# A change to a kernel

A Trainium2 kernel in raw Bass. Each change is traced through the code before it is run; then its result is given, and at the end why.

## The inputs

From the reference program:

~~~python
D_MODEL = 1024
BATCH = 1
SEQ = 256
DEPTH = 2
RET_HEADS = 4
RET_HEAD_DIM = D_MODEL // 8
D_RET = RET_HEADS * RET_HEAD_DIM
RET_CHUNK = 128
ROPE_BASE = 10000.0
POOL_WINDOWS = (2, 4, 8, 16)
POOL_GROUPS = 4
POOL_GROUP_DIM = D_MODEL // 8
D_POOL = POOL_GROUPS * POOL_GROUP_DIM
POOL_OUT_GROUP_DIM = D_MODEL // POOL_GROUPS
D_CONV = D_MODEL // 2
CONV_WIDTH = 31
D_FF = 2816
N_BRANCHES = 3
EPS = 1e-6
D_IN = 4 * D_RET + D_POOL + 2 * D_CONV + N_BRANCHES * D_MODEL
kernel_name = "hybrid_retention_pool_conformer_macaron"
_drawn_inputs = setup_inputs
def setup_inputs(seed: int = 0) -> dict:
    key = jax.random.key(seed)
    ks = jax.random.split(key, 24)
    f32 = jnp.float32
    L, D = DEPTH, D_MODEL
    def nrm(k, shape, scale):
        return jax.random.normal(k, shape, f32) * scale
    def gain(k, shape):
        return 1.0 + 0.05 * jax.random.normal(k, shape, f32)
    return {
        "x": jax.random.normal(ks[0], (BATCH, SEQ, D), f32),
        "positions": jnp.broadcast_to(jnp.arange(SEQ, dtype=jnp.int32)[None, :], (BATCH, SEQ)),
        "norm_ffn1": gain(ks[1], (L, D)),
        "w_ffn1_in": nrm(ks[2], (L, D, 2 * D_FF), D ** -0.5),
        "w_ffn1_out": nrm(ks[3], (L, D_FF, D), D_FF ** -0.5),
        "norm_mix": gain(ks[4], (L, D)),
        "w_in": nrm(ks[5], (L, D, D_IN), D ** -0.5),
        "gate_bias": nrm(ks[6], (L, N_BRANCHES * D), 0.02),
        "w_ret_out": nrm(ks[7], (L, D_RET, D), D_RET ** -0.5),
        "w_pool": nrm(ks[8], (L, POOL_GROUPS, POOL_GROUP_DIM, POOL_OUT_GROUP_DIM), POOL_GROUP_DIM ** -0.5),
        "pool_scale": gain(ks[9], (L, D)),
        "conv_w": nrm(ks[10], (L, CONV_WIDTH, D_CONV), CONV_WIDTH ** -0.5),
        "conv_b": nrm(ks[11], (L, D_CONV), 0.02),
        "conv_ln_g": gain(ks[12], (L, D_CONV)),
        "conv_ln_b": nrm(ks[13], (L, D_CONV), 0.02),
        "w_conv_out": nrm(ks[14], (L, D_CONV, D), D_CONV ** -0.5),
        "w_out": nrm(ks[15], (L, D, D), D ** -0.5),
        "norm_ffn2": gain(ks[16], (L, D)),
        "w_ffn2_in": nrm(ks[17], (L, D, 2 * D_FF), D ** -0.5),
        "w_ffn2_out": nrm(ks[18], (L, D_FF, D), D_FF ** -0.5),
        "norm_final": gain(ks[19], (D,)),
    }
def setup_inputs(seed=0):
    import zlib
    import numpy as np
    out = dict(_drawn_inputs(seed))
    spreads = {}
    factors = {'gate_bias': 8.0, 'conv_b': 3.251, 'conv_ln_b': 7.02}
    for name, (base, spread) in spreads.items():
        noise = np.random.default_rng([zlib.crc32(name.encode()), seed]).standard_normal(out[name].shape)
        drawn = base * np.exp(spread * noise) if base else spread * noise
        out[name] = __import__('jax').numpy.asarray(drawn.astype(out[name].dtype))
    for name, factor in factors.items():
        out[name] = (out[name] * factor).astype(out[name].dtype)
    return out
~~~

## The kernel

This version passes the check below. Parts that the changes do not touch are left out, as marked.

~~~python
from contextlib import ExitStack
import concourse.bass as bass
import numpy as np
from concourse import mybir
ALU = mybir.AluOpType
ACT = mybir.ActivationFunctionType
F32 = mybir.dt.float32
F32R = mybir.dt.float32r
BF16 = mybir.dt.bfloat16
I32 = mybir.dt.int32
U8 = mybir.dt.uint8
U16 = mybir.dt.uint16
P = 128
L = 2
D = 1024
S = 256
T = S // P
KT = D // P
F = 2816
FT = F // P
FB = F // 256
HEADS, DH = 4, 128
GROUPS = 4
CH = 4
TAPS = 31
PAD = TAPS - 1
NB = 512
EPS = 1e-6
ROPE_BASE = 10000.0
WINDOWS = (2, 4, 8, 16)
OUT_CHUNKS = [list(range(4)), [4, 5]] + [list(range(k, k + 4)) for k in range(6, FT, 4)]
FFN_CHUNKS = FB + len(OUT_CHUNKS)
MIX = FFN_CHUNKS
(M_A, M_B, M_Q, M_K, M_V, M_G, M_P, M_GATE_POOL, _, M_POOL, M_GATE_RET, _, M_RET, M_GATE_CONV, _,
 M_CONV, M_OUT, _) = range(MIX, MIX + 18)
FFN2 = MIX + 18
CHUNKS = FFN2 + FFN_CHUNKS
HALVES = 2 * CHUNKS
ALL_HALVES = L * HALVES
# ... lines 40 to 45 stand in the diff
              M_GATE_CONV + 1: 12}
POOLED, RET, CONV = 0, 1, 2
GATE_OF = {POOLED: 1, RET: 0, CONV: 2}
M_GATE = [M_GATE_POOL, M_GATE_RET, M_GATE_CONV]
M_BRANCH = [M_POOL, M_RET, M_CONV]
RAWS = 7
HIGHS = 5
FIRST = 4
QUARTERS = 4 * FIRST
HALF_SIZE = dict.fromkeys(range(CHUNKS), 2048)
HALF_SIZE[FB + 1] = HALF_SIZE[FFN2 + FB + 1] = 1024
HALF_SIZE[M_POOL] = 512
IN_BANK = {g: g % 2 for g in range(FB)}
IN_BANK |= {FFN2 + b: b % 2 for b in range(FB)}
IN_BANK |= {g: (g - MIX) % 2 for g in range(MIX, M_POOL)}
IN_BANK |= {M_GATE_RET: 1, M_GATE_RET + 1: 0, M_GATE_CONV: 1, M_GATE_CONV + 1: 0}
def out_bank(n):
    return 1 - n
PAR_GAIN = {0: 0, 1: KT, 3: 2 * KT}
PAR_CONV_W = 3 * KT
PAR_CONV_B = PAR_CONV_W + CH * TAPS
PAR_LN_G = PAR_CONV_B + CH
PAR_LN_B = PAR_LN_G + CH
PARAMS = PAR_LN_B + CH
TWO_PI_PARTS = []
_rest = 2 * np.pi
for _ in range(3):
    _e = 2.0 ** (np.floor(np.log2(_rest)) - 7)
    TWO_PI_PARTS.append(float(np.floor(_rest / _e) * _e))
    _rest -= TWO_PI_PARTS[-1]
TWO_PI_PARTS.append(float(np.float32(_rest)))
ANGLES_READY = 1 + T + 2 + len(TWO_PI_PARTS) + 1
ROUND = 1.5 * 2.0 ** 23
PI_BELOW = 3.1415925
NORM_AT = {0: 0, 1: 1, 3: 2}
SEAM = {key: i for i, key in enumerate([(0, 1), (0, 3), (1, 0), (1, 1), (1, 3)])}
ADDS_BEFORE = {0: CHUNKS - 1, 1: MIX - 1, 3: FFN2 - 1}
def trunk(nc, x_in, positions, weights_in, gate_bias, pool_scale, norm_final, params, ident_in,
          inv_freq_in, decay_in, band_in, first_in, out):
    with ExitStack() as ctx:
        def sb(name, shape, dt=F32):
            return ctx.enter_context(nc.sbuf_tensor(name, shape, dt))
        def sem(name):
            return ctx.enter_context(nc.semaphore(name))
        x = sb("x", [P, T, D])
        operands_at = nc.sbuf_base
        xT_hi = sb("xT_hi", [P, KT, S], F32R)
        xT_lo = sb("xT_lo", [P, KT, S], F32R)
# ... lines 94 to 153 left out
        ua = place("ua", [P, T, NB])
        ub = place("ub", [P, T, NB])
        qk = place("qk", [P, 2, T, NB])
        v = place("v", [P, T, NB])
        g_silu = place("g_silu", [P, T, NB])
        pin = place("pin", [P, T, NB])
# ... lines 160 to 181 left out
        acc = ctx.enter_context(nc.psum_tensor("acc", [P, T, 2, NB], F32))
        tr = ctx.enter_context(nc.psum_tensor("tr", [P, 2, NB], F32))
        ret = ctx.enter_context(nc.psum_tensor("ret", [P, T, NB], F32))
# ... lines 185 to 190 left out
        first_landed = [sem(f"first_landed{i}") for i in range(QUARTERS)]
# ... lines 192 to 198 left out
        first_x_hi = sem("first_x_hi")
# ... lines 200 to 216 left out
        silu_ready = sem("silu_ready")
        meansq_ready = sem("meansq_ready")
        eps_added = sem("eps_added")
        rs_ready = sem("rs_ready")
        pow_done = sem("pow_done")
        u_ready = sem("u_ready")
        u_split = sem("u_split")
        u_turned = [sem(f"u_turned{t}") for t in range(T)]
        u_whole = sem("u_whole")
        pad_zero = sem("pad_zero")
        conv_step = sem("conv_step")
        rot_step = sem("rot_step")
        rot_ready = sem("rot_ready")
        qk_split = sem("qk_split")
        qk_turned = [sem(f"qk_turned{t}") for t in range(T)]
        qk_whole = sem("qk_whole")
        ret_split = sem("ret_split")
        ret_turned = [sem(f"ret_turned{t}") for t in range(T)]
        ret_whole = sem("ret_whole")
        ret_lo_ready = sem("ret_lo_ready")
        inner_done = sem("inner_done")
        head_sumsq_ready = sem("head_sumsq_ready")
        head_meansq_ready = sem("head_meansq_ready")
        head_eps_added = sem("head_eps_added")
        head_rs_ready = sem("head_rs_ready")
        ret_ready = sem("ret_ready")
        side_hi_ready = sem("side_hi_ready")
        conv_lo_ready = sem("conv_lo_ready")
        yn_split = sem("yn_split")
        yn_turned = [sem(f"yn_turned{t}") for t in range(T)]
        yn_joined = sem("yn_joined")
        conv_active = sem("conv_active")
        gate_ready = sem("gate_ready")
        merged_ret = sem("merged_ret")
        merged_all = sem("merged_all")
        merged_split = sem("merged_split")
        merged_turned = [sem(f"merged_turned{c}") for c in (0, 1)]
        merged_joined = sem("merged_joined")
        merged_lo_ready = sem("merged_lo_ready")
        ln_stats_ready = sem("ln_stats_ready")
        ln_mean_ready = sem("ln_mean_ready")
        ln_var_ready = sem("ln_var_ready")
        ln_rstd_ready = sem("ln_rstd_ready")
        ln_shift_ready = sem("ln_shift_ready")
        constants_set = sem("constants_set")
        setup_dve = sem("setup_dve")
        setup_act = sem("setup_act")
        end_meansq_ready = sem("end_meansq_ready")
        end_summed = sem("end_summed")
        end_eps_added = sem("end_eps_added")
        end_totalled = sem("end_totalled")
        end_rs_ready = sem("end_rs_ready")
        end_weighted = sem("end_weighted")
        end_added = sem("end_added")
        end_parted = sem("end_parted")
        out_ready = [sem(f"out_ready{n}") for n in (0, 1)]
        PRODUCT = {}
        USE_OF_BANK = {}
        TURN = {}
        uses = [[0, 0] for _ in range(T)]
        def gain(l, norm, k):
            return par[:, l, PAR_GAIN[norm] + k:PAR_GAIN[norm] + k + 1]
        def piece(l, norm, t, c):
            return 4 * SEAM[l, norm] + 2 * t + c
        def moved(l, t, c):
            return 3 * l + 2 * t + c - 1
        def tokens(t):
            return slice(t * P, (t + 1) * P)
        def columns(n):
            return slice(n * NB, (n + 1) * NB)
        def bank(name):
            return tr[:, TURN[name] % 2, :]
        def first_x(k):
            return first[:, KT + k * STEP:KT + k * STEP + S]
        def first_weights(i):
            if i < KT:
                return first[:, KT + i * STEP + S:KT + (i + 1) * STEP]
            return raw[:, i // 4, columns(i % 4)]
        def first_gain(k):
            return first[:, k:k + 1]
        def splits(hf):
            return hf - FIRST + 1
        def loads(hf):
            return hf // RAWS + (hf % RAWS >= FIRST)
        def size(hf):
            return HALF_SIZE[hf // 2 % CHUNKS]
        def wait_half_used(e, hf):
            l, g, second = hf // HALVES, hf // 2 % CHUNKS, hf % 2
            if g == M_POOL:
                e.wait_ge(mm_done, PRODUCT[l, g, 1, second])
            elif second:
                e.wait_ge(mm_done, PRODUCT[l, g, 1, 1 if (l, g, 1, 1) in PRODUCT else 0])
            else:
                e.wait_ge(front_used, l * (CHUNKS - 1) + g + (g < M_POOL))
        def wait_product(e, l, g, t, n=0):
            e.wait_ge(mm_done, PRODUCT[l, g, t, n])
        def wait_acc_taken(e, l, g, t, n=0):
            b, before = USE_OF_BANK[l, g, t, n]
# ... lines 315 to 319 left out
        def load_step(e, k):
            a, b = (KT + k * STEP if k else 0), KT + (k + 1) * STEP
            e.dma_start(first[:, a:b], first_in[P * a:P * b].rearrange("(p n) -> p n", p=P)
                        ).then_inc(first_landed[k], 16)
        block = ctx.enter_context(nc.Block())
        @block.tensor
        def _(pe):
            def done(mm, key):
                mm.then_inc(mm_done, 1)
                PRODUCT[key] = len(PRODUCT) + 1
            def wait_acc_free(l, g, t, n, b):
                before = uses[t][b]
                USE_OF_BANK[l, g, t, n] = b, before
                uses[t][b] += 1
                pe.wait_ge(taken[t][b], before)
            def wait_tr_free(name):
                k = len(TURN)
                TURN[name] = k
                pe.wait_ge(tr_taken[k % 2], k // 2)
            def product(o, lhs, rhs, first, last):
                (a_hi, a_lo), (b_hi, b_lo) = lhs, rhs
                nc.tensor.matmul(o, a_hi, b_hi, start=first, stop=False)
                nc.tensor.matmul(o, a_hi, b_lo, start=False, stop=False)
                return nc.tensor.matmul(o, a_lo, b_hi, start=False, stop=last)
            def weights(hf, a, n):
                s = slice(a, a + n)
                return w_hi[:, hf % HIGHS, s], w_lo[:, hf % RAWS, s]
            def xT(k, t):
                return xT_hi[:, k, tokens(t)], xT_lo[:, k, tokens(t)]
            def in_block(l, g, t, norm=None, mid={}):
                b = IN_BANK[g]
                wait_acc_free(l, g, t, 0, b)
                for k in range(KT):
                    hf = l * HALVES + 2 * g + k // 4
                    if t == 0 and k % 4 == 0:
                        pe.wait_ge(lo_split, splits(hf))
                    if norm is not None and k % 4 == 0:
                        pe.wait_ge(x_lo_ready, piece(l, norm, t, k // 4) + 1)
                    mm = product(acc[:, t, b, :], xT(k, t), weights(hf, k % 4 * NB, NB),
                                 k == 0, k == KT - 1)
                    if t == 1 and k == 3:
                        mm.then_inc(front_used, 1)
                    if k == KT - 1:
                        done(mm, (l, g, t, 0))
                    if k in mid:
                        mid[k]()
            def first_blocks():
                for g in (0, 1):
                    b = IN_BANK[g]
                    for t in range(T):
# ... lines 370 to 377 stand in the diff
                                             start=k == 0, stop=False)
                        if g == 0:
                            pe.wait_ge(first_x_lo, k + 1)
                        for t in range(T):
                            nc.tensor.matmul(acc[:, t, b, :], xT_lo[:, k, tokens(t)], w_high,
                                             start=False, stop=False)
                        pe.wait_ge(first_lo, KT * g + k + 1)
                        for t in range(T):
                            mm = nc.tensor.matmul(acc[:, t, b, :], xT_hi[:, k, tokens(t)], w_low,
                                                  start=False, stop=k == KT - 1)
                            if k == KT - 1:
                                done(mm, (0, g, t, 0))
                        if k == 3:
                            mm.then_inc(front_used, 1)
            def two_blocks(l, g, norm):
                in_block(l, g, 0, norm)
                in_block(l, g + 1, 0)
                in_block(l, g, 1, norm)
                in_block(l, g + 1, 1)
            def wide(l, g, use, t, lhs, ks, first, last, mid={}):
                m = len(ks) // 2
                for n in (0, 1):
                    b = out_bank(n)
                    closed = last or (l, g, t, n) == (L - 1, CHUNKS - 2, 1, 1)
                    if first:
                        wait_acc_free(l, use, t, n, b)
                    for i, k in enumerate(ks):
                        hf = l * HALVES + 2 * g + i // m
                        if t == 0 and n == 0 and i % m == 0:
                            pe.wait_ge(lo_split, splits(hf))
                        mm = product(acc[:, t, b, :], lhs(k, t),
                                     weights(hf, i % m * D + n * NB, NB),
                                     first and i == 0, closed and i == len(ks) - 1)
                        if t == 1 and n == 1 and i == m - 1:
                            mm.then_inc(front_used, 1)
                        if i == len(ks) - 1 and (last or t == n == 1):
                            done(mm, (l, g, t, n if last else 0))
                        if (n, i) in mid:
                            mid[n, i]()
            def transpose4(name, sources):
                wait_tr_free(name)
                for i, s in enumerate(sources):
                    mm = nc.tensor.transpose(bank(name)[:, i * P:(i + 1) * P], s, ident)
                mm.then_inc(tr_full, 1)
            def turn_merged(l):
                pe.wait_ge(merged_all, l * 4 + 1)
# ... lines 424 to 460 left out
            def last_products(l, g, ks):
                m = len(ks) // 2
                for i, k in enumerate(ks):
                    hf = l * HALVES + 2 * g + i // m
                    mm = product(acc[:, 1, out_bank(0), :], hT(k, 1), weights(hf, i % m * D, NB),
                                 False, i == len(ks) - 1)
                done(mm, (l, g, 1, 0))
                for part in (0, 1):
                    for i, k in enumerate(ks):
                        hf = l * HALVES + 2 * g + i // m
                        mm = product(ret[:, part, 0:256], hT(k, 1),
                                     weights(hf, i % m * D + NB + part * 256, 256),
                                     i == 0, i == len(ks) - 1)
                    done(mm, (l, g, 1, 1 + part))
            def side(k, t):
                return sideT_hi[:, k, tokens(t)], sideT_lo[:, k, tokens(t)]
            def pooled(l, i):
# ... lines 478 to 483 left out
                for c in (0, 1):
# ... lines 485 to 490 left out
                    mm = nc.tensor.matmul(o[:, 0:reach], pin[:, 0, s], band[:, grp, 0:reach],
                                          start=False, stop=True, skip_group_check=True)
                mm.then_inc(tr_full, 1)
# ... lines 494 to 501 left out
            def inner(l, hd):
# ... lines 503 to 506 left out
                nc.tensor.matmul(ret[:, 0, s], st[:, hd % 2, 0:P], v[:, 0, s],
                                 start=True, stop=True)
                nc.tensor.matmul(ret[:, 1, s], st[:, hd % 2, P:S], v[:, 0, s],
                                 start=True, stop=False)
                nc.tensor.matmul(ret[:, 1, s], st[:, hd % 2, S:S + P], v[:, 1, s],
                                 start=False, stop=True).then_inc(inner_done, 1)
            def pool_product(l):
                for t in range(T):
                    for n in (0, 1):
# ... lines 516 to 521 left out
                        for grp in (2 * n, 2 * n + 1):
                            c = (grp - 2 * n) * 256
                            mm = product(acc[:, t, b, c:c + 256], side(grp, t),
                                         weights(hf, c, 256), True, True)
                        done(mm, (l, M_POOL, t, n))
            def mixer(l):
                two_blocks(l, M_A, 1)
                in_block(l, M_Q, 0)
                in_block(l, M_Q, 1)
                in_block(l, M_K, 0)
                in_block(l, M_K, 1)
                in_block(l, M_V, 0)
                in_block(l, M_V, 1)
                in_block(l, M_G, 0)
                in_block(l, M_G, 1)
                in_block(l, M_P, 0)
                in_block(l, M_P, 1, mid={3: lambda: scores(l, 0), 5: lambda: scores(l, 1)})
                in_block(l, M_GATE_POOL, 0, mid={3: lambda: inner(l, 0), 4: lambda: inner(l, 1),
                                                 5: lambda: pooled(l, 0),
                                                 7: lambda: pooled(l, 1)})
                in_block(l, M_GATE_POOL, 1, mid={3: lambda: scores(l, 2), 5: lambda: scores(l, 3)})
                in_block(l, M_GATE_POOL + 1, 0, mid={3: lambda: inner(l, 2),
                                                     5: lambda: inner(l, 3)})
                in_block(l, M_GATE_POOL + 1, 1)
                pool_product(l)
                in_block(l, M_GATE_RET, 0)
                in_block(l, M_GATE_RET, 1)
                in_block(l, M_GATE_RET + 1, 0)
                in_block(l, M_GATE_RET + 1, 1)
                for t in range(T):
                    pe.wait_ge(ret_lo_ready, l * T + t + 1)
                    wide(l, M_RET, M_RET, t, side, range(4), True, True)
                in_block(l, M_GATE_CONV, 0)
                in_block(l, M_GATE_CONV, 1, mid={4: lambda: turn_y(l, 0), 5: lambda: turn_y(l, 1)})
                in_block(l, M_GATE_CONV + 1, 0)
                in_block(l, M_GATE_CONV + 1, 1)
                pe.wait_ge(conv_lo_ready, l * T + 1)
                wide(l, M_CONV, M_CONV, 0, side, range(4), True, True)
                pe.wait_ge(conv_lo_ready, l * T + 2)
                wide(l, M_CONV, M_CONV, 1, side, range(4), True, True,
                     {(0, 1): lambda: turn_merged(l)})
                wait_tr_taken(pe, ("m", l))
                wide(l, M_OUT, M_OUT, 0, xT, range(4), True, False)
                pe.wait_ge(merged_lo_ready, moved(l, 0, 1) + 1)
                wide(l, M_OUT + 1, M_OUT, 0, xT, range(4, 8), False, True)
                for c in (0, 1):
                    pe.wait_ge(merged_lo_ready, moved(l, 1, c) + 1)
                    wide(l, M_OUT + c, M_OUT, 1, xT, range(4 * c, 4 * c + 4), c == 0, c == 1)
            def keep_busy(n):
                one = nc.const_aps.tensor(1.0, (P, 1), BF16)
                for _ in range(n):
                    nc.tensor.matmul(ret[:, 0, :], one.broadcast_to([P, P]),
                                     one.broadcast_to([P, NB]), start=True, stop=True)
            keep_busy(9)
            for l in range(L):
                ffn(l, 0, (l, 1))
                mixer(l)
                ffn(l, 1, (l + 1, 0) if l + 1 < L else None)
        @block.sync
        def _(sp):
            def turn_h(l, f, b):
                at = (2 * l + f) * FB + b
                sp.wait_ge(h_split, T * (at + 1))
                sp.wait_ge(h_whole, at)
                sp.dma_start_transpose(hT_planes[:].rearrange("p a (g n) -> p (a g) n", n=P),
                                       h_planes[:].rearrange("p a k t n -> p (a k t n)")
                                       ).then_inc(h_turned, 16)
            def turn_x(l, norm, t, c):
                at = piece(l, norm, t, c)
                sp.wait_ge(x_split, at + 1)
                if at > 1:
                    sp.wait_ge(x_joined, at - 1)
                sp.dma_start_transpose(xT_planes[c][:].rearrange("p a (g n) -> p (a g) n", n=P),
                                       x_planes[c].rearrange("p a k n -> p (a k n)")
                                       ).then_inc(x_turned[c], 16)
            def turn_u(l, t):
                sp.wait_ge(u_split, l * T + t + 1)
                sp.dma_start_transpose(qkT_planes[:, t].rearrange("p a h n -> p (a h) n"),
                                       qk_planes[:, t].rearrange("p a h n -> p (a h n)")
                                       ).then_inc(u_turned[t], 16)
            def turn_qk(l, i, t):
                at = 2 * T * l + T * i + t
                sp.wait_ge(qk_split, at + 1)
                if at >= T:
                    sp.wait_ge(qk_whole, at - T + 1)
                sp.dma_start_transpose(qkT_planes[:, t].rearrange("p a h n -> p (a h) n"),
                                       qk_planes[:, t].rearrange("p a h n -> p (a h n)")
                                       ).then_inc(qk_turned[t], 16)
            def turn_merged(l, t, c):
                sp.wait_ge(merged_split, moved(l, t, c) + 1)
                if t == c == 1:
                    sp.wait_ge(merged_joined, moved(l, 0, 1) + 1)
                sp.dma_start_transpose(retT_planes[:, c].rearrange("p a h n -> p (a h) n"),
                                       ret_planes[:, c].rearrange("p a h n -> p (a h n)")
                                       ).then_inc(merged_turned[c], 16)
            def turn_yn(l, t):
                sp.wait_ge(yn_split, l * T + t + 1)
                sp.dma_start_transpose(retT_planes[:, t].rearrange("p a h n -> p (a h) n"),
                                       ret_planes[:, t].rearrange("p a h n -> p (a h n)")
                                       ).then_inc(yn_turned[t], 16)
            def turn_ret(l, t):
                sp.wait_ge(ret_split, l * T + t + 1)
                sp.dma_start_transpose(retT_planes[:, t].rearrange("p a h n -> p (a h) n"),
                                       ret_planes[:, t].rearrange("p a h n -> p (a h n)")
# ... lines 626 to 632 stand in the diff
                sp.dma_start(raw[:, i // 4, s], half_in(i // 4)[:, s]
                             ).then_inc(first_landed[i], 16)
            def load_x(t):
                sp.dma_start(x[:, t, :], x_in.rearrange("a (t p) d -> p (a t) d", p=P)[:, t, :]
                             ).then_inc(x_landed[t], 16)
            load_x(0)
            for hf in range(FIRST, ALL_HALVES):
                if hf == FIRST + 2:
                    load_x(1)
                if hf >= RAWS:
                    wait_half_used(sp, hf - RAWS)
                n = size(hf)
                sp.dma_start(raw[:, hf % RAWS, 0:n], half_in(hf)[:, 0:n]
                             ).then_inc(raw_landed[hf % RAWS], 16)
                if hf % HALVES == 2 * FFN2:
                    turn_merged(hf // HALVES, 0, 1)
                    turn_merged(hf // HALVES, 1, 0)
                if hf % HALVES == 2 * FFN2 + 1:
                    turn_merged(hf // HALVES, 1, 1)
                for at, norm in ((0, 0), (MIX, 1), (FFN2, 3)):
                    if (hf // HALVES, norm) in SEAM:
                        for ahead, t, c in ((2, 0, 0), (2, 0, 1), (3, 1, 0), (3, 1, 1)):
                            if hf % HALVES == 2 * at + ahead:
                                turn_x(hf // HALVES, norm, t, c)
                l, g = hf // HALVES, (hf % HALVES - RAWS - 1) // 2
                for f in (0, 1):
                    if hf % 2 == 0 and f * FFN2 <= g < f * FFN2 + FB:
                        turn_h(l, f, g - f * FFN2)
                for t in range(T):
                    if hf % HALVES == 2 * M_B + t + RAWS:
                        turn_u(l, t)
                    if hf % HALVES == 2 * M_K + RAWS:
                        turn_qk(l, 0, t)
                    if hf % HALVES == 2 * M_V + RAWS:
                        turn_qk(l, 1, t)
                    if hf % HALVES == 2 * M_POOL + 1 + RAWS:
                        turn_ret(l, t)
                    if hf % HALVES == 2 * M_GATE_CONV + 1 + RAWS:
                        turn_yn(l, t)
            for t in range(T):
                sp.wait_ge(out_ready[1], t + 1)
                sp.dma_start(out.rearrange("a (t p) d -> p (a t) d", p=P)[:, t, columns(1)],
                             weighted[:, t, columns(1)]).then_inc(stored, 16)
            sp.wait_ge(stored, 16 * 2 * T)
# ... lines 677 to 682 stand in the diff
                n = size(hf)
                act.wait_ge(raw_landed[hf % RAWS], 16 * loads(hf))
                if hf // 2 % CHUNKS == M_POOL:
                    act.wait_ge(pool_scaled, 2 * (hf // HALVES) + hf % 2 + 1)
                if hf >= HIGHS:
                    wait_half_used(act, hf - HIGHS)
                nc.scalar.copy(w_hi[:, hf % HIGHS, 0:n], raw[:, hf % RAWS, 0:n]
                               ).then_inc(hi_split, 1)
            def cast_first(i):
                hf, s = i // 4, columns(i % 4)
                act.wait_ge(first_landed[i], 16)
                nc.scalar.copy(w_hi[:, hf, s], first_weights(i)).then_inc(first_hi, 1)
            def first_x_high(k):
                act.wait_ge(first_landed[k], 16)
                nc.scalar.activation(xT_hi[:, k, :], first_x(k), ACT.Copy, scale=first_gain(k)
                                     ).then_inc(x_hi_ready, 1)
            def wait_x(l, norm, t, c):
                if l == 0 and norm == 0:
                    act.wait_ge(x_landed[t], 16)
                elif norm == 0:
                    wait_acc_taken(act, l - 1, FFN2 + FB, t, c)
                else:
                    wait_acc_taken(act, l, FB if norm == 1 else M_OUT, t, c)
            def split_x(l, norm, t, c):
                wait_x(l, norm, t, c)
                act.wait_ge(x_turned[c], 16 * (piece(l, norm, t, c) // 2))
                nc.scalar.copy(x_planes[c],
                               x[:, t, columns(c)].bitcast(U16)
                               .rearrange("p (k n a) -> p a k n", k=4, a=2)).then_inc(x_split, 1)
            def x_high(l, norm, t, c):
                act.wait_ge(x_joined, piece(l, norm, t, c) + 1)
                for i in range(4):
                    k = 4 * c + i
                    nc.scalar.activation(xT_hi[:, k, tokens(t)], x_whole[:, i, :],
                                         ACT.Copy, scale=gain(l, norm, k)
                                         ).then_inc(x_hi_ready, 1)
            def square(l, norm, t):
                for c in (0, 1):
                    wait_x(l, norm, t, c)
                at = l * 6 + 2 * NORM_AT[norm] + t
                if at:
                    act.wait_ge(meansq_ready, at)
                nc.scalar.activation(squares[:], x[:, t, :], ACT.Square, scale=D ** -0.5,
                                     accum_out=meansq[:, t:t + 1]).then_inc(meansq_ready, 1)
            def split_h(l, f, b, t):
                at = (2 * l + f) * FB + b
# ... lines 729 to 866 left out
            def head_squares(l, t):
                act.wait_ge(inner_done, l * HEADS + HEADS)
                for hd in range(HEADS):
                    s = slice(hd * P, (hd + 1) * P)
                    nc.scalar.activation(squares[:, t * NB + hd * P:t * NB + (hd + 1) * P],
                                         ret[:, t, s], ACT.Square,
# ... lines 873 to 917 left out
            def mixer(l):
# ... lines 919 to 967 left out
                gate_tanh(l, POOLED, 1, 0)
                cast(ahead(M_POOL))
                gate_tanh(l, POOLED, 1, 1)
                cast(ahead(M_POOL) + 1)
                cast(ahead(M_GATE_RET))
                split_ret(l, 0)
                split_ret(l, 1)
                cast(ahead(M_GATE_RET) + 1)
                gate_tanh(l, RET, 0, 0)
                for t in range(T):
                    ret_out(l, t)
                    ret_high(l, t)
                cast(ahead(M_GATE_RET + 1))
                gate_tanh(l, RET, 0, 1)
                cast(ahead(M_GATE_RET + 1) + 1)
                gate_tanh(l, RET, 1, 0)
                cast(ahead(M_RET))
                gate_tanh(l, RET, 1, 1)
                cast(ahead(M_RET) + 1)
                cast(ahead(M_GATE_CONV))
                cast(ahead(M_GATE_CONV) + 1)
                cast(ahead(M_GATE_CONV + 1))
                ln_apply(l, 0)
                split_yn(l, 0)
                ln_apply(l, 1)
                split_yn(l, 1)
                gate_tanh(l, CONV, 0, 0)
                gate_tanh(l, CONV, 0, 1)
                conv_silu(l, 0)
                conv_high(l, 0)
                conv_silu(l, 1)
                conv_high(l, 1)
                gate_tanh(l, CONV, 1, 0)
                cast(ahead(M_GATE_CONV + 1) + 1)
                gate_tanh(l, CONV, 1, 1)
                cast(ahead(M_CONV))
                merged_high(l, 0, 0)
                split_merged(l, 0, 1)
                split_merged(l, 1, 0)
                cast(ahead(M_CONV) + 1)
                merged_high(l, 0, 1)
                split_merged(l, 1, 1)
                cast(ahead(M_OUT))
                merged_high(l, 1, 0)
                merged_high(l, 1, 1)
# ... lines 1013 to 1019 stand in the diff
            square(0, 0, 0)
            cast(FIRST)
            for l in range(L):
                ffn(l, 0, (l, 1))
                if l == 0:
                    act.wait_ge(setup_dve, ANGLES_READY)
                    nc.scalar.activation(sin[:, :, 0, :], cos[:], ACT.Sin).then_inc(setup_act, 1)
                    nc.scalar.activation(sin[:, :, 1, :], cos[:], ACT.Sin, scale=0.5
                                         ).then_inc(setup_act, 1)
                mixer(l)
                ffn(l, 1, (l + 1, 0) if l + 1 < L else None)
            def last_square(t, s, slot):
                nc.scalar.activation(squares[:, s], x[:, t, s], ACT.Square, scale=D ** -0.5,
                                     accum_out=end_meansq[:, slot, t:t + 1]
                                     ).then_inc(end_meansq_ready, 1)
            def store(t):
                act.wait_ge(end_rs_ready, t + 1)
                act.wait_ge(end_weighted, 2 * t + 1)
                nc.scalar.activation(weighted[:, t, columns(0)], weighted[:, t, columns(0)],
                                     ACT.Copy, scale=end_rs[:, t:t + 1]).then_inc(out_ready[0], 1)
                act.wait_ge(out_ready[0], t + 1)
                act.dma_start(out.rearrange("a (t p) d -> p (a t) d", p=P)[:, t, columns(0)],
                              weighted[:, t, columns(0)]).then_inc(stored, 16)
            for n in (0, 1):
                wait_acc_taken(act, L - 1, FFN2 + FB, 0, n)
                last_square(0, columns(n), n)
            store(0)
            wait_acc_taken(act, L - 1, FFN2 + FB, 1, 0)
            last_square(1, columns(0), 0)
            act.wait_ge(end_added, 2)
            last_square(1, slice(NB, NB + 256), 1)
            store(1)
        @block.vector
        def _(dve):
            for i, value in enumerate((-0.5, EPS, 0.5, 1.0 / DH)):
                nc.vector.memset(small[:, i:i + 1], value).then_inc(constants_set, 1)
            x_high_count = [0]
            def sub(hf):
                if hf >= ALL_HALVES:
                    return
                n = size(hf)
                dve.wait_ge(hi_split, splits(hf))
                nc.vector.tensor_tensor(w_lo[:, hf % RAWS, 0:n], raw[:, hf % RAWS, 0:n],
                                        w_hi[:, hf % HIGHS, 0:n].bitcast(F32),
                                        ALU.subtract).then_inc(lo_split, 1)
            def sub_first(i):
                hf, s = i // 4, columns(i % 4)
                dve.wait_ge(first_hi, i + 1)
# ... lines 1068 to 1078 stand in the diff
                nc.vector.scalar_tensor_tensor(xT_lo[:, k, :], first_x(k), first_gain(k),
                                               xT_hi[:, k, :].bitcast(F32), ALU.mult, ALU.subtract
                                               ).then_inc(first_x_lo, 1)
            def add_x(l, g, use, t, n, half):
                wait_product(dve, l, g, t, n)
                xs = x[:, t, columns(n)]
                b = USE_OF_BANK[l, use, t, n][0]
                nc.vector.scalar_tensor_tensor(xs, acc[:, t, b, :], 0.5 if half else 1.0, xs,
                                               ALU.mult, ALU.add).then_inc(taken[t][b], 1)
            def add_next(l, norm, t, n):
                if l == 0 and norm == 0:
                    return
                if norm == 0:
                    add_x(l - 1, CHUNKS - 1, FFN2 + FB, t, n, True)
                elif norm == 1:
                    add_x(l, MIX - 1, FB, t, n, True)
                else:
                    add_x(l, FFN2 - 1, M_OUT, t, n, False)
            def x_join(l, norm, t, c):
                dve.wait_ge(x_turned[c], 16 * (piece(l, norm, t, c) // 2 + 1))
                dve.wait_ge(x_lo_ready, piece(l, norm, t, c))
                nc.vector.tensor_copy(hT_whole[:].rearrange("p k n -> p (k n)").bitcast(U16)
                                      .rearrange("p (m a) -> p a m", a=2), xT_planes[c][:]
                                      ).then_inc(x_joined, 1)
            def x_low(l, norm, t, c):
                x_high_count[0] += 4
                dve.wait_ge(x_hi_ready, x_high_count[0])
                for i in range(4):
                    k = 4 * c + i
                    a = nc.vector.scalar_tensor_tensor(
                        xT_lo[:, k, tokens(t)], x_whole[:, i, :],
                        gain(l, norm, k), xT_hi[:, k, tokens(t)].bitcast(F32),
                        ALU.mult, ALU.subtract)
                a.then_inc(x_lo_ready, 1)
            def h_merge(l, f, b):
                at = (2 * l + f) * FB + b
                dve.wait_ge(h_turned, 16 * (at + 1))
                dve.wait_ge(hT_hi_ready, at)
                dve.wait_ge(hT_lo_ready, at)
                nc.vector.tensor_copy(
                    hT_whole[:].rearrange("p k n -> p (k n)").bitcast(U16)
                    .rearrange("p (m a) -> p a m", a=2), hT_planes[:]).then_inc(h_whole, 1)
            def h_low(l, f, b):
                dve.wait_ge(hT_hi_ready, (2 * l + f) * FB + b + 1)
                nc.vector.tensor_tensor(hT_lo[:, 2 * b:2 * b + 2, :], hT_whole[:],
                                        hT_hi[:, 2 * b:2 * b + 2, :].bitcast(F32),
# ... lines 1125 to 1222 left out
            def rotary(l, i, t):
                g = (M_Q, M_K)[i]
                a = acc[:, t, IN_BANK[g], :].rearrange("p (h s n) -> p h s n", h=HEADS, s=2)
                r = rot[:].rearrange("p a n -> p (a n)")[:, 0:NB]
# ... lines 1227 to 1230 left out
                cs = cos[:, t:t + 1, :].broadcast_to([P, 2 * HEADS, DH // 2])
# ... lines 1232 to 1236 left out
                for s in (0, 1):
                    sn = sin[:, t, s:s + 1, :].broadcast_to([P, HEADS, DH // 2])
# ... lines 1239 to 1266 left out
            def scale_pool(l, n):
# ... lines 1268 to 1270 left out
                nc.vector.tensor_tensor(raw[:, hf % RAWS, 0:NB], raw[:, hf % RAWS, 0:NB],
# ... lines 1272 to 1307 left out
            def retained(l, t):
                dve.wait_ge(head_rs_ready, l + 1)
                for hd in range(HEADS):
                    s = slice(hd * P, (hd + 1) * P)
                    a = nc.vector.scalar_tensor_tensor(ua[:, t, s], ret[:, t, s],
# ... lines 1313 to 1485 left out
            for k in range(KT):
                first_x_low(k)
                sub_first(k)
            for i in range(KT, QUARTERS):
# ... lines 1490 to 1523 left out
            for part in (0, 1):
                s = slice(NB + part * 256, NB + part * 256 + 256)
                dve.wait_ge(end_added, part + 1)
                add_last(ret[:, part, 0:256], s, (L - 1, CHUNKS - 1, 1, 1 + part))
# ... lines 1528 to 1534 left out
        def _(pool):
# ... lines 1536 to 1548 left out
            def load_bias(l, br):
                row = GATE_OF[br] * D
                pool.dma_start(bias[:],
                               gate_bias.rearrange("l (o n) -> l o n", o=1)[l, :, row:row + D]
                               .broadcast_to([P, D])).then_inc(bias_landed, 16)
# ... lines 1554 to 1557 left out
            def mixer(l):
# ... lines 1559 to 1564 left out
                pool.dma_start(scale_row[:], pool_scale.rearrange("l (o n) -> l o n", o=1)[l]
                               .broadcast_to([P, D])).then_inc(scale_landed, 16)
# ... lines 1567 to 1570 left out
                nc.gpsimd.tensor_tensor(flat[1], flat[0], small[:, 3:4].broadcast_to([P, 8]),
                                        ALU.mult).then_inc(head_meansq_ready, 1)
                pool.wait_ge(head_meansq_ready, l + 1)
                nc.gpsimd.tensor_tensor(flat[2], flat[1], small[:, 1:2].broadcast_to([P, 8]),
                                        ALU.add).then_inc(head_eps_added, 1)
                pool.wait_ge(head_eps_added, l + 1)
                nc.gpsimd.tensor_tensor(flat[3], flat[2], small[:, 0:1].broadcast_to([P, 8]),
# ... lines 1578 to 1583 left out
                nc.gpsimd.tensor_tensor(ln_rstd, ln_var, small[:, 0:1].broadcast_to([P, T]),
# ... lines 1585 to 1599 left out
            pool.dma_start(bias[:], norm_final.rearrange("(o n) -> o n", o=1).broadcast_to([P, D])
# ... lines 1601 to 1633 left out
def inv_freq_table():
    half = DH // 2
    f = np.float32(ROPE_BASE) ** (-np.arange(half, dtype=np.float32) / np.float32(half))
    return np.ascontiguousarray(np.broadcast_to(f.astype(np.float32), (P, half)))
def in_order_of_use(w):
# ... lines 1639 to 1644 left out
    for g0, n in ((0, "1"), (FFN2, "2")):
        w_i = w[f"w_ffn{n}_in"].reshape(L, KT, P, 2, FB, 256)
        w_o = w[f"w_ffn{n}_out"].reshape(L, FT, P, D)
        for b in range(FB):
            put(g0 + b, w_i[:, :, :, :, b].reshape(L, KT, P, NB))
        for i, ks in enumerate(OUT_CHUNKS):
            put(g0 + FB + i, w_o[:, ks[0]:ks[-1] + 1])
    for g, c in W_IN_BLOCK.items():
        put(g, w["w_in"].reshape(L, KT, P, -1, NB)[:, :, :, c])
# ... lines 1654 to 1656 left out
    for i in (0, 1):
        put(M_OUT + i, w["w_out"].reshape(L, KT, P, D)[:, 4 * i:4 * i + 4])
    return stream.reshape(-1)
def kernel(**inputs):
# ... lines 1661 to 1679 left out
    by_features = arrays["x"][0].T.reshape(KT, P, S)
    w_first = arrays["weights"][:2 * HALF].reshape(2, P, 4, NB).transpose(0, 2, 1, 3)
    steps = np.concatenate([by_features, w_first.reshape(KT, P, NB)], axis=2)
# ... lines 1683 to 1692 left out
~~~

## The check

Each version is built for the chip and then run in the instruction-level simulator with its race detector on. The run must end, and the outputs must be finite and agree with the reference within bounds. A version can fail by a data race, a semaphore race, a deadlock, NaN or inf, wrong values, a read of memory that it has not written, or a refusal by the build. The simulator fills memory that was never written with NaN and refuses most reads of bytes that still belong to an earlier tile.

## Change 1, to the kernel above

~~~diff
--- before.py
+++ after.py
@@ -40,6 +40,7 @@
 HALF_AT = 2048
 HALF = P * HALF_AT
 STEP = S + NB
+DVE_HIGH = 3
 FIRST_SIZE = KT + KT * STEP
 W_IN_BLOCK = {M_A: 5, M_B: 6, M_Q: 0, M_K: 1, M_V: 2, M_G: 3, M_P: 4, M_GATE_POOL: 9,
               M_GATE_POOL + 1: 10, M_GATE_RET: 7, M_GATE_RET + 1: 8, M_GATE_CONV: 11,
@@ -370,8 +371,8 @@
                         wait_acc_free(0, g, t, 0, b)
                     for k in range(KT):
                         w_high, w_low = weights(2 * g + k // 4, k % 4 * NB, NB)
-                        if g == k == 0:
-                            pe.wait_ge(first_x_hi, 1)
+                        if g == 0 and k < DVE_HIGH:
+                            pe.wait_ge(first_x_hi, k + 1)
                         pe.wait_ge(first_hi, KT * g + k + 1)
                         for t in range(T):
                             nc.tensor.matmul(acc[:, t, b, :], xT_hi[:, k, tokens(t)], w_high,
@@ -626,7 +627,7 @@
                                        ).then_inc(ret_turned[t], 16)
             def half_in(hf):
                 return weights_in[hf * HALF:(hf + 1) * HALF].rearrange("(p n) -> p n", p=P)
-            for k in range(KT):
+            for k in (0, 1, 3, 4, 5, 6, 7):
                 load_step(sp, k)
             for i in range(KT, QUARTERS):
                 s = columns(i % 4)
@@ -677,6 +678,8 @@
         @block.scalar
         def _(act):
             nc.scalar.preload_act_table_set("silu_and_others")
+            act.wait_ge(first_landed[0], 1)
+            load_step(act, 2)
             def cast(hf):
                 if hf >= ALL_HALVES:
                     return
@@ -1013,7 +1016,8 @@
                 seam(l, 3, ahead(M_OUT))
             cast_first(0)
             for k in range(1, KT):
-                first_x_high(k)
+                if k >= DVE_HIGH:
+                    first_x_high(k)
                 cast_first(k)
             for i in range(KT, QUARTERS):
                 cast_first(i)
@@ -1068,11 +1072,11 @@
                 nc.vector.tensor_tensor(w_lo[:, hf, s], first_weights(i), w_hi[:, hf, s].bitcast(F32),
                                         ALU.subtract).then_inc(first_lo, 1)
             def first_x_low(k):
-                if k == 0:
+                if k < DVE_HIGH:
                     dve.wait_ge(first_landed[k], 16)
                     nc.vector.tensor_scalar(xT_hi[:, k, :], first_x(k), first_gain(k), None,
                                             ALU.mult).then_inc(first_x_hi, 1)
-                    dve.wait_ge(first_x_hi, 1)
+                    dve.wait_ge(first_x_hi, k + 1)
                 else:
                     x_high_count[0] += 1
                     dve.wait_ge(x_hi_ready, x_high_count[0])
~~~

### Trace

1. The diff, hunk by hunk.
 - Constants: adds `DVE_HIGH = 3`.
 - `first_blocks` on the tensor engine: the wait on `first_x_hi` goes from `g == k == 0`, value 1, to `g == 0 and k < DVE_HIGH`, value `k + 1`.
 - Sync: the `load_step` loop skips k = 2.
 - Scalar, start of stream: a wait `first_landed[0]` >= 1, then `load_step(act, 2)`, which writes `first` and increments `first_landed[2]`.
 - Scalar, first-block loop: `first_x_high(k)` runs only for k >= 3, so `x_hi_ready` gets fewer increments.
 - Vector `first_x_low`: k < 3 takes the branch that computes `xT_hi[:, k, :]` itself and increments `first_x_hi`; its wait becomes `k + 1`.

2. Constants and slices. `STEP` = 256 + 512 = 768 and `KT` = 8. For k = 2, `a` = 8 + 1536 = 1544 and `b` = 8 + 2304 = 2312. The write is `first[:, 1544:2312]` from `first_in[128*1544:128*2312]`, the slice that the sync engine loaded before. Sync keeps 0, 1, 3, 4, 5, 6, 7, so together the eight steps cover 0 to 6152 = `FIRST_SIZE`, each once. `load_step` is defined before the block and takes the engine as its argument. `act.dma_start` is already used in `store`. Destination and source keep dtype F32, so no cast reaches a hardware queue.

3. Is the scalar wait at 1 a danger? `first_landed[0]` is incremented by one DMA, by 16. The Trainium skill's DMA page says that an intermediate value does not tell which bytes have landed. So the question is whether anything reads bytes on the strength of this wait. The next instruction is the DMA of step 2, whose destination 1544:2312 is disjoint from step 0's 0:776, and whose source is another DRAM range. Readers of step 0 on the scalar engine come later: `cast_first(0)` has `act.wait_ge(first_landed[i], 16)`. The wait at 1 is only pacing. No other DMA increments that semaphore (quarters 8 to 15 use their own indices), so there is one producer and it is never cleared on a printed line. Whatever the split of the 16, the value is certainly passed, since sync issues step 0 without needing anything from the scalar engine: `load_x(0)` follows the first loads in sync's stream.

4. `first_landed[2]`: one increment of 16, now from the scalar queue. Its waiters are `cast_first(2)` (16) on the scalar engine and `first_x_low(2)` (16) on the vector engine. The two HWDGE queues are not ordered with one another, but steps 2 and 3 write disjoint columns, so nothing relies on an order. The scalar queue issues this one copy here and no transpose; the printed transposes stay on sync, so the skill's two-stream transpose fault is not created. Who else owns the bytes of `first` at that time? Its allocation is on left-out lines; the load is still near the start of the kernel, before any scalar or vector use of step data, and sync formerly issued it with no wait at all.

5. Vector, k = 0: waits `first_landed[0]` 16, writes `xT_hi[:, 0]`, `first_x_hi` 0 to 1, waits 1, then the subtract form reads `xT_hi[:, 0]`. k = 1: waits `first_landed[1]`, writes, counter 2, waits 2. k = 2: counter 3, waits 3. With the old value 1 the read of k = 1 could have been stale, since the DVE page says DRAIN does not make a same-engine read-after-write safe; here the waits are 2 and 3. The only printed producer is this branch, in order on one engine.

6. Gains: `first_gain(k)` is `first[:, k:k+1]`, columns 0 to 7, which only step 0 loads. The vector engine waited for all 16 of `first_landed[0]` at k = 0, which covers the gains of k = 1 and 2. The scalar engine's first `first_x_high` is now k = 3; `cast_first(0)` ahead of it waited for the same 16.

7. `x_hi_ready` count. Scalar: k = 3 to 7, five increments where seven were. Vector: the `else` branch runs for k = 3 to 7 and `x_high_count` becomes 1, 2, 3, 4, 5. k = 3 waits 1, met by `first_x_high(3)`; k = 7 waits 5. At the first seam `x_low` raises the count to 9 and `x_high` has added four, total 9. The offset of two is gone on both sides alike, because the count is a running list rather than a constant. Any further user of `x_hi_ready` would be on left-out lines.

8. Tensor engine, g = 0. k = 0: `first_x_hi` 1 and `first_hi` 1. k = 1: 2 and 2. k = 2: 3 and 3. k = 3: only `first_hi` 4. Does `first_hi` 4 cover the scalar's `xT_hi[:, 3]`? The scalar order is `first_x_high(3)`, `cast_first(3)`; the skill gives ScalarE a strict FIFO queue, and this is the pairing for k = 3 to 7 as it stood. k = 7 waits 8. For g = 1 the same engine has already passed `first_x_hi` 3 and `first_hi` 8, so all eight `xT_hi` slices are written. Low parts keep `first_x_lo` k + 1.

9. Cycles? Vector's k = 1 comes after `sub_first(0)`, which waits `first_hi` 1. That comes from `cast_first(0)`, needing only `first_landed[0]`. `cast_first(1)` needs `first_landed[1]`, `cast_first(2)` needs `first_landed[2]`, issued earlier on its own engine. Neither engine waits on the tensor engine in this chain. The tensor engine's k = 2 wait needs vector k = 2, which needs `first_hi` 2. No loop forms.

10. Moved writes: the vector engine now writes `xT_hi[:, 1]` and `[:, 2]`. Their next writer is `x_high` for norm 1, which waits `x_joined`, incremented by the vector engine long after its first loop. The tensor reads before it are covered by `wait_x`, which follows products. The operand form (`tensor_scalar`, F32 in, F32R out, `[P,1]` scalar, SBUF only) is legal for VectorE and gives the same product with the gain. `first_x_low`'s subtract takes its reference from the very value written, so hi + lo still recovers the scaled x.

11. Weighing. Counters balance, the gains are landed, each new write has a wait in front of its readers, and no cycle was found. The riskiest new access is the tensor engine's read of `xT_hi[:, 1]` and `[:, 2]` written by the vector engine, closed by `pe.wait_ge(first_x_hi, k + 1)`. The residual doubts are the partial wait at 1, should the detector dislike it, and unseen users of `x_hi_ready`. The forecast is a pass.

Verdict before the run: it passes the check (chance of passing: 88 in 100).

### Result

The version failed with a semaphore race.

~~~text
SemaphoreRace: Activation (I-6283) waits for semaphore $113 first_landed0 >= 1, which can be met part-way through SP (I-5602) (incremented it to 16): on hardware the wait may pass before all of it has landed.
~~~

## Trying a fix

The message says that Activation waits for `first_landed0` >= 1, while SP makes the one increment that carries it to 16. The line is `act.wait_ge(first_landed[0], 1)`, added by change 1 in front of `load_step(act, 2)`. Its producer is `load_step(sp, 0)`, which ends in `.then_inc(first_landed[k], 16)`. The Trainium skill's DMA page says that only the full 16 means landed data, so a wait at 1 can pass inside that increment. Step 3 took it for harmless pacing, because step 2 writes other columns, but the check refuses the partial count itself. A repair can wait for the whole increment and still let the scalar engine issue step 2 after step 0. The count on this line supplies both. The other printed waits on `first_landed` ask for 16 already.

~~~diff
--- before.py
+++ after.py
@@ -679,5 +679,5 @@
         def _(act):
             nc.scalar.preload_act_table_set("silu_and_others")
-            act.wait_ge(first_landed[0], 1)
+            act.wait_ge(first_landed[0], 16)
             load_step(act, 2)
             def cast(hf):
~~~

The wait now counts the one increment in full, so it cannot pass part-way. Step 0 is issued by the sync engine, which waits for nothing before it, and `cast_first(0)` already waited for the same 16, so no cycle appears. No count or space total moves. Step 2 is issued later, which its two waiters at 16 allow for. The remaining risk is a second fault behind the first, such as a left-out user of `x_hi_ready`. A pass is likely. Chance of passing: 93 in 100.

The patched version passed the check.

The run confirms that the count of 16 removes the reported race and that no second fault stops the simulated run; the patched version was not run on a chip. The patch cures the fault and keeps change 1 whole. It gives up the overlap of step 2's load with the tail of step 0. Removing the wait would be another place to mend, since the two steps share no bytes, but that was not tried.

## Why change 1 failed

The deciding rule, which the message states, is that a wait may not be satisfiable part-way through one DMA's increment. It applies whatever the waiter does next. Before the change, the sync engine issued all eight steps with no wait between them, and the printed waits on these semaphores asked for the full count.

By the printed code a chip would not be harmed: the refused wait guards only a DMA into columns disjoint from step 0's, and the printed users of step 0's bytes come at or after a full wait on their own engine. The checker alone objects.

The trace in hindsight. Step 3 went wrong. "The wait at 1 is only pacing" answers whether data is read too early, which it is not; it does not answer whether the check accepts a threshold of 1 on an increment of 16. Having one producer was taken as enough, although that producer is itself up to 16 separate completions. The added line beside `.then_inc(first_landed[k], 16)` showed the mismatch. Step 11 mentioned "the partial wait at 1" only as a residual doubt and ranked it below an access already closed.

Step 4's remark that sync formerly issued the load with no wait holds. Its words "before any scalar or vector use of step data" go too far for the vector engine: no printed line holds that engine's first use of step 0, in `first_x_low(0)`, until the scalar engine has issued step 2. The recounted figures of steps 2 and 7 hold: 1544, 2312, 6152, five `x_hi_ready` increments, then 9 at the first seam. The patched version passed with the lines of steps 5 to 10 as change 1 left them.

To carry over. When a change adds a wait on a DMA's semaphore, compare its threshold with the full increments of 16, even if the wait only paces later work and guards no data: this check reports a threshold that can be met part-way through one DMA.
